# A change to a kernel

A Trainium2 kernel in Tile. Each change is traced through the code before it is run; then its result is given, and at the end why.

## The inputs

From the reference program:

~~~python
D_MODEL = 1024
BATCH = 1
SEQ = 512
DEPTH = 2
N_MEM = 256
HEAD_DIM = 64
ROPE_DIM = HEAD_DIM // 4
ROPE_THETA = 500000.0
RMS_EPS = 1e-6
N_TOK_HEADS = 12
N_MEM_HEADS = 4
MIX_WIDTH = (N_TOK_HEADS + N_MEM_HEADS) * HEAD_DIM
MEM_Q = N_MEM_HEADS * HEAD_DIM
D_FF = ((8 * D_MODEL // 3 + 255) // 256) * 256
Q_BLOCK = 128
DSA_KV_RANK = 128
DSA_NOPE = HEAD_DIM - ROPE_DIM
IDX_HEADS = 8
IDX_DIM = 64
DSA_TOPK_MAX = 256
DSA_COLS = [N_TOK_HEADS * HEAD_DIM, DSA_KV_RANK, ROPE_DIM,
            IDX_HEADS * IDX_DIM, IDX_DIM, IDX_HEADS, MEM_Q]
NSA_GROUPS = 2
NSA_HPG = N_TOK_HEADS // NSA_GROUPS
CMP_LEN = 32
CMP_STRIDE = 16
CMP_HIDDEN = 128
SLC_LEN = 64
SLC_TOP_MAX = 16
WIN = 512
NSA_Q_BLOCK = 64
FORCE_SCORE = 1e9
NSA_KV = NSA_GROUPS * HEAD_DIM
NSA_COLS = [N_TOK_HEADS * HEAD_DIM, NSA_KV, NSA_KV, NSA_KV, NSA_KV, NSA_KV, NSA_KV,
            N_TOK_HEADS * 3, MEM_Q]
N_A = (DEPTH + 1) // 2
N_B = DEPTH // 2
N_MIXERS = 2
N_GLA_LAYERS = (DEPTH + 1) // 2
def setup_inputs(seed=0):
    out = dict(first_inputs(seed))
    for name, value in second_inputs(seed + 1).items():
        if name != "x":
            out[name + "_2"] = value
    return out
def setup_inputs(seed=0):
    import zlib
    import numpy as np
    out = dict(_drawn_inputs(seed))
    spreads = {}
    factors = {'mem_norm': 8.0,
     'dsa_ckv_norm': 4.453,
     'nsa_cmp_pos_k': 64.0,
     'gla_b_gate_up_2': 8.0,
     'swa_sinks_2': 8.0,
     'ffn_norm': 3.913,
     'nsa_cmp_pos_v': 5.606,
     'nsa_cmp_k_w1': 4.038,
     'nsa_cmp_k_w2': 3.84}
    for name, (base, spread) in spreads.items():
        noise = np.random.default_rng([zlib.crc32(name.encode()), seed]).standard_normal(out[name].shape)
        drawn = base * np.exp(spread * noise) if base else spread * noise
        out[name] = __import__('jax').numpy.asarray(drawn.astype(out[name].dtype))
    for name, factor in factors.items():
        out[name] = (out[name] * factor).astype(out[name].dtype)
    return out
~~~

## The kernel

This version passes the check below. Parts that the changes do not touch are left out, as marked.

~~~python
import functools
from contextlib import ExitStack
import numpy as np
import concourse.bass as bass
import concourse.tile as tile
from concourse import mybir
from concourse._compat import with_exitstack
F32 = mybir.dt.float32
F32R = mybir.dt.float32r
AF = mybir.ActivationFunctionType
ALU = mybir.AluOpType
AX = mybir.AxisListType
P = 128
S = 512
D = 1024
KC = 8
# ... lines 17 to 33 left out
ALL = slice(0, S)
HALVES = (slice(0, 256), slice(256, 512))
G_ATTN, G_MEM, G_FFN, G_FIN, G_MIXPRE, G_MIXPOST, G_MLPPRE, G_MLPPOST = 0, 2, 4, 6, 7, 9, 11, 13
G_BOUT = 15
G_BIN = 16
def _consts():
# ... lines 40 to 46 left out
    ang = np.arange(S, dtype=np.float64)[:, None] * inv[None, :]
# ... lines 48 to 52 left out
    tok = np.arange(S).reshape(NB, P).T
# ... lines 54 to 61 left out
def run(fs):
    for f in fs:
        f()
# ... lines 65 to 70 left out
def mesh(a, b):
    out = []
    weave([functools.partial(out.append, f) for f in a], ([functools.partial(out.append, f) for f in b], 0, 1))
    return out
def weave(main, *fills):
    n, at = len(main), [0] * len(fills)
    for i, f in enumerate(main):
        f()
        for j, (fs, a, b) in enumerate(fills):
            while at[j] < len(fs) and (i + 1 - a * n) * len(fs) >= (at[j] + 1) * (b - a) * n:
                fs[at[j]]()
                at[j] += 1
    for j, (fs, a, b) in enumerate(fills):
        run(fs[at[j]:])
class Core:
# ... lines 86 to 95 left out
    def uid(self, s):
        self.n += 1
        return f"{s}_{self.n}"
    def blk(self, shape, dt, name):
        return self.bp.tile(list(shape), dt, tag="blk", name=self.uid(name))
    def pair(self, name):
        return self.blk([P, 2, S], F32R, name)
    def sm(self, shape, tag, bufs, dt=F32):
        return self.sp.tile(list(shape), dt, tag=tag, name=self.uid(tag), bufs=bufs)
    def lt(self, shape, tag, bufs, dt=F32):
        return self.lp.tile(list(shape), dt, tag=tag, name=self.uid(tag), bufs=bufs)
    def t2(self, shape=(P, S), dt=F32):
        return self.sm(shape, "t2", 3, dt)
    def t4(self, shape=(P, S), dt=F32):
        return self.sm(shape, "sm_s", 6, dt)
    def fd(self, shape=(P, S), dt=F32):
        return self.sm(shape, "fd", 2, dt)
    def t1(self, shape=(P, 256), dt=F32):
        return self.sm(shape, "t1", 4, dt)
    def psum(self, tag, dt=F32):
# ... lines 116 to 118 left out
        if tag == self.more:
            self.nm += 1
            if self.nm % (2 if tag == "acc" else 3) == 0:
                tag = "more"
        return self.pp.tile([P, 512], dt, tag=tag, name=self.uid(tag), bufs=1 if tag in ("acc", "more") else 2)
# ... lines 124 to 128 left out
    def acc(self):
        return self.psum("acc")
# ... lines 131 to 152 left out
    def sums(self, srcs, sl=ALL, scale=None):
        acc = self.sm([P, S], "rb", 2)
        if scale is None:
            for h in HALVES:
                if sl.start <= h.start and h.stop <= sl.stop:
                    self.sums_in(srcs(h), acc[:, h])
        else:
            for c, x in enumerate(srcs):
                o = self.t2() if c else acc
                self.A.activation(o[:, sl], x, AF.Square, scale=scale(c))
                if c:
                    self.V.tensor_tensor(acc[:, sl], acc[:, sl], o[:, sl], ALU.add)
        return self.sums_out(sl, acc)
    def sums_in(self, pairs, out, st=None, last=True):
        st = {} if st is None else st
        for x in pairs:
            o = self.t2([P, 2, 256])
            self.A.activation(o, x, AF.Square)
            if "a" in st:
                self.V.tensor_tensor(st["a"], st["a"], o, ALU.add)
            else:
                st["a"] = o
        if last:
            self.V.tensor_tensor(out, st["a"][:, 0], st["a"][:, 1], ALU.add)
    def sums_out(self, sl, acc):
        ps = self.gm()
        for b in range(sl.start // P, sl.stop // P):
            self.T.matmul(ps[:, b:b + 1], acc[:, b * P:(b + 1) * P], self.ones[:, 0:1], start=True, stop=True)
        return ps[:, sl.start // P:sl.stop // P]
    def rsqrt(self, v, n):
        s = self.sm([P, 16], "rs_s", 2)
        y = self.sm([P, 16], "rsq", 6)
        t = self.sm([P, 16], "rs_t", 2)
        self.A.activation(s[:, :n], v, AF.Sqrt)
        self.V.reciprocal(y[:, :n], s[:, :n])
        self.V.tensor_tensor(t[:, :n], y[:, :n], y[:, :n], ALU.mult)
        self.V.scalar_tensor_tensor(t[:, :n], t[:, :n], -0.5, v, ALU.mult, ALU.mult)
        self.V.scalar_tensor_tensor(y[:, :n], t[:, :n], 1.5, y[:, :n], ALU.add, ALU.mult)
        return y[:, :n]
    def meanv(self, ssum, n, dim, mul=None):
        v = self.sm([P, 16], "mv", 4)[:, :n]
        if mul is None:
            self.V.tensor_scalar(v, ssum, 1.0 / dim, EPS, ALU.mult, ALU.add)
        else:
            self.V.scalar_tensor_tensor(v, ssum, 1.0 / dim, mul, ALU.mult, ALU.mult)
            self.V.tensor_scalar(v, v, EPS, None, ALU.add)
        return v
    def rms(self, sl=ALL, srcs=None):
        srcs = srcs or self.xp
        n = (sl.stop - sl.start) // P
        return self.rsqrt(self.meanv(self.sums(srcs, sl), n, D), n)
    def xp(self, sl):
        return [self.x[:, c:c + 2, sl] for c in range(0, KC, 2)]
    def bcast(self, y, nb=NB, out=None):
        n = nb * P
        dg = self.t2()
        self.V.tensor_tensor(dg[:, :n].rearrange("p (b t) -> p b t", t=P),
                             self.ident[:, None, :].to_broadcast([P, nb, P]),
                             y[:, :, None].to_broadcast([P, nb, P]), ALU.mult)
        ps = self.gm()
        self.T.matmul(ps[:, :n], self.ones, dg[:, :n], start=True, stop=True)
        if out is None:
            out = self.sm([P, S], "rb", 2)[:, :n]
        self.A.activation(out, ps[:, :n], AF.Copy)
        return out
    def act_of(self, gain, sl=ALL, into=None):
        out = into or [self.pair("act") for _ in range(KC)]
        run(self.act_steps(gain, sl, out))
        return out
    def act_steps(self, gain, sl, out):
        return [lambda c=c: self.scaled(gain, sl, c, out[c][:, 0, sl], out[c][:, 1, sl]) for c in range(KC)]
    def act_half(self, gain, sl):
        ts = [self.blk([P, 2, 2, 256], F32R, "ah") for _ in range(4)]
        out = [(ts[c // 2][:, c % 2, 0], ts[c // 2][:, c % 2, 1]) for c in range(KC)]
        for c, o in enumerate(out):
            self.scaled(gain, sl, c, *o)
        return out
    def scaled(self, gain, sl, c, hi, lo):
        self.A.activation(hi, self.x[:, c, sl], AF.Copy, scale=gain(c))
        self.V.scalar_tensor_tensor(lo, self.x[:, c, sl], gain(c), hi.bitcast(F32), ALU.mult, ALU.subtract)
    def xs(self, sl=ALL):
        return [self.x[:, c, sl] for c in range(KC)]
    def gain(self, col, c):
        return self.gains[:, col * KC + c:col * KC + c + 1]
    def gainf(self, col):
        return lambda c: self.gain(col, c)
# ... lines 239 to 263 left out
    def tm_outer(self, act, ws, width):
        ps = [self.ps() for _ in range(NB)]
        for k in range(KC):
            for b, o in enumerate(ps):
# ... lines 268 to 270 left out
    def tr4(self, srcs, tag="gm"):
        ps = self.psum(tag, F32R)
        for j, x in enumerate(srcs):
# ... lines 274 to 297 left out
    def k_stack(self, src, out):
# ... lines 299 to 302 left out
        for i, st in enumerate((sh, sl)):
# ... lines 304 to 308 left out
    def rope(self, x, nh, eng=None, b0=0):
        e, nb = eng or self.G, x.shape[1]
        wide = lambda t, n: t[:, b0:b0 + nb, None, :].to_broadcast([P, nb, nh, n])
        t, u = (self.t1([P, nb, nh, 16]) for _ in range(2))
# ... lines 313 to 315 left out
        e.tensor_tensor(x[:, :, :, 0:16], t, u, ALU.add)
# ... lines 317 to 320 left out
    def softmax(self, sc, p, bias, m, z):
        self.V.tensor_tensor_reduce(p, sc, bias, -SCALE, 3.0e38, ALU.add, ALU.min, accum_out=m)
# ... lines 323 to 337 left out
        ps = self.psum("tr")
# ... lines 339 to 342 left out
    def causal_tasks(self, qk, half, biases, gate, done, last, engs):
        v = {}
        def task(blocks):
# ... lines 346 to 353 left out
            def softmax():
                w["p"] = self.t4()
                w["z"] = self.sm([P, 2], "sm_z", 6)
                m = self.sm([P, 2], "sm_m", 4)
                for i, (b, s) in enumerate(zip(blocks, cols)):
                    self.softmax(w["sc"][:, s], w["p"][:, s], biases[b], m[:, i:i + 1], w["z"][:, i:i + 1])
            def norm():
                r = self.sm([P, 2], "nm_r", 6)
                self.V.reciprocal(r[:, :nb], w["z"][:, :nb])
                for i, (b, s) in enumerate(zip(blocks, cols)):
# ... lines 364 to 393 left out
    def pv(self, acc, parts, start, stop):
        n = len(parts)
        def one(i, e):
            v, p, t0 = parts[i]
            return self.T.matmul(acc[e * 64:e * 64 + 64, t0:t0 + p[e].shape[-1]], v[e], p[e],
# ... lines 399 to 404 left out
    def causal_parts(self, half, vals, ps):
        if half == 0:
            return [((vals(c),) * 2, [p[:, s] for p in ps], c * P) for c, s in enumerate((slice(0, 256), slice(256, 384)))]
        return [((vals(c),) * 2, [p[:, c, t:] for p in ps], t) for c, t in enumerate((0, 0, 0, P))]
    def cat_pair(self, cat, j, pair, sl=ALL):
        self.split(pair, cat[j][:, 0, sl], cat[j][:, 1, sl])
    def mem_steps(self, layer, out):
# ... lines 412 to 415 left out
        def load(i):
            raw = self.wraw().rearrange("p (c t) -> p c t", c=4)
            hi, lo = (self.blk([P, 4, 256], F32R, "ma") for _ in range(2))
            self.nc.sync.dma_start(raw, self.a["memT"][:, 4 * i:4 * i + 4])
            if first:
                self.sums_in([raw[:, c:c + 2] for c in (0, 2)], sq[:, 0:256], st, i == 1)
            for c in range(4):
                g = self.gain(G_MEM + layer, 4 * i + c)
# ... lines 424 to 426 left out
        def stats():
            sl = slice(0, 256)
            r = self.rsqrt(self.meanv(self.sums_out(sl, sq), 2, D), 2)
            self.V.tensor_copy(self.mr, r)
            self.bcast(self.mr, 2, self.mrb)
        sq, st = first and self.sm([P, S], "rb", 2), {}
# ... lines 433 to 446 left out
        def values():
            pv = [self.gm(), self.gm()]
            for i in range(2):
                w = self.wunit(self.a["w_memv"][layer][:, i * 1024:(i + 1) * 1024], 1024, self.G)
                for c, ps in enumerate(pv):
# ... lines 452 to 457 left out
            for c, ps in enumerate(pv):
                self.A.activation(vt[:, c], ps[:, :256].rearrange("p (h d) -> p h d", h=4), AF.Copy,
                                  scale=self.mr[:, c:c + 1])
        return ([lambda i=i: load(i) for i in range(2)] + ([stats] if first else [])
                + [lambda u=u: keys(u) for u in range(2)] + [values])
    def mem_tasks(self, kv, cat, half):
        tasks = []
        for j in range(2):
            accs, buf = {}, {}
            tasks += [self.mem_task(kv, cat, j, half, i, accs, buf) for i in range(2)]
        return tasks
    def mem_task(self, kv, cat, j, half, i, accs, buf):
        w = {}
        b = 2 * half + i
        def s0():
            w["sc"] = sc = self.psum("ps")
            for e in range(2):
                kt = kv["k"][j]
                self.scores(cat[6 + j][:, e], b, (kt[:, 0, e], kt[:, 1, e]), 256, sc[:, e * 256:e * 256 + 256])
        def softmax():
            sc = w["sc"]
            m = self.sm([P, 2], "mm_m", 4)
            w["z"] = z = self.sm([P, 2], "mm_z", 6)
# ... lines 481 to 486 left out
        def norm():
            r = self.sm([P, 2], "nm_r", 6)
            self.V.reciprocal(r, w["z"])
            for e in range(2):
                self.normalize(w["p"][:, e * 256:e * 256 + 256], r[:, e:e + 1], None, "G")
        def trans():
            w["ps"] = self.transposes(w["p"], 512)
        def s2():
            if i == 0:
                buf["b"] = self.blk([P, 4, 256], F32, "pt")
            self.pt_copy(buf["b"][:, :, i * P:(i + 1) * P], w["ps"].rearrange("p (c t) -> p c t", t=P))
        def s3():
            if i == 0:
                return
            accs["a"] = acc = self.acc()
            self.pv(acc, [([kv["v"][0][:, c, 2 * j + e] for e in range(2)],
                           [buf["b"][:, 2 * e + c] for e in range(2)], 0) for c in range(2)], True, True)
        def s4():
            if i:
                self.pair_half(accs["a"], cat, 6 + j, half)
        return s0, softmax, norm, trans, s2, s3, s4
    def pair_half(self, acc, cat, j, half):
        self.cat_pair(cat, j, acc[:, 0:256], slice(half * 256, half * 256 + 256))
    def proj(self, cat, w, sl, evac, tag="any", eng=None):
        def step(u):
            wu, ps = self.wunit(w[u], eng=eng), self.psum(tag)[:, sl]
            self.gemm_fm(cat, [wu], [ps], sl)
            evac(u, ps)
        return [functools.partial(step, u) for u in range(KC)]
    def feed(self, nh, chunk, w_down, out):
        groups, hid = _groups(nh), {}
        def up(gi, act, sl=ALL, tag="any", eng=None):
            def step(i, j):
                t = hid.setdefault((gi, i), None) or self.pair("hid")
                hid[gi, i] = t
                chunk(j, t, act, sl, tag, eng)
            return [functools.partial(step, i, j) for i, j in enumerate(groups[gi])]
        def down(gi, sl=ALL):
            gk = len(groups[gi])
            nper = 8 // gk
            def step(u):
                w = self.wunit(w_down[groups[gi][0] + u])
                for i in range(nper):
                    ps = self.ps()[:, sl]
                    for k in range(gk):
                        s = slice((i * gk + k) * P, (i * gk + k + 1) * P)
                        self.mm3(ps, (w[0][:, s], w[1][:, s]), self.part(hid[gi, k], sl), k == 0, k == gk - 1)
                    out(u * nper + i, ps, sl, gi == 0)
            return [functools.partial(step, u) for u in range(KC // nper)]
        return up, down, len(groups) - 1
    def hidden(self, sl):
        return (self.t1(), self.t1()) if sl.stop - sl.start <= 256 else (self.t4(), self.t4())
    def glu(self, layer, cat):
        h0, h1 = HALVES
        gain = self.gainf(G_FFN + layer)
        w_in, w_o, v = self.a["w_ffn"][layer], self.a["w_o"][layer], {}
        def add(n, ps, sl):
            self.V.tensor_tensor(self.x[:, n, sl], ps, self.x[:, n, sl], ALU.add)
        def chunk(j, o, act, sl, tag, eng):
            ws = [self.wunit(w_in[u], eng=eng) for u in (j, FF1 + j)]
            if sl == ALL:
                outs = [self.psum(tag), self.psum(tag)]
            else:
                ps = self.psum(tag)
                outs = [ps[:, 0:256], ps[:, 256:512]]
            for w, ps in zip(ws, outs):
                self.gemm_fm(act, [w], [ps], sl)
            t, u = self.hidden(sl)
            self.V.tensor_tensor(t, outs[0], v["rb"][:, sl], ALU.mult)
            self.A.activation(t, t, AF.Silu)
            self.V.tensor_tensor(u, outs[1], v["rb"][:, sl], ALU.mult)
            self.G.tensor_tensor(u, u, t, ALU.mult)
            self.split(u, o[:, 0, sl], o[:, 1, sl], eng)
        up, down, last = self.feed(FF1, chunk, self.a["w_down"][layer], lambda n, ps, sl, first: add(n, ps, sl))
        def stats(sl):
            if sl == h0:
                v["rb"] = self.sm([P, S], "rb", 2)
            self.bcast(self.rms(sl), 2, v["rb"][:, sl])
        ah = []
        def first():
            ah.extend(self.act_half(gain, h0))
# ... lines 568 to 579 stand in the diff
                run(down(gi - 1))
            run(down(last))
        return fill, rest
    def post_steps(self, m, ss, gcol, sl, r2=None):
        nb = (sl.stop - sl.start) // P
        v = {}
        def stats():
            v["y"] = y = self.post_norm(ss(), sl, r2)
            for i, t in enumerate(m()):
                if i % 2:
                    self.V.tensor_scalar(t, t, y[:, i:i + 1], None, ALU.mult)
                else:
                    self.A.activation(t, t, AF.Copy, scale=y[:, i:i + 1])
        def group(i):
            ps = self.gm()
            n = nb * P
            for c in range(2):
                for j, t in enumerate(m()):
                    f = slice((2 * i + c) * P, (2 * i + c + 1) * P)
                    self.T.transpose(ps[:, c * n + j * P:c * n + (j + 1) * P], t[:, f], self.ident)
            for c in range(2):
                x = self.x[:, 2 * i + c, sl]
                self.V.scalar_tensor_tensor(x, ps[:, c * n:(c + 1) * n], self.gain(gcol, 2 * i + c), x, ALU.mult, ALU.add)
        return stats, group
    def post_norm(self, ss, sl, r2):
        nb = (sl.stop - sl.start) // P
        b = slice(sl.start // P, sl.stop // P)
        ssum = self.sm([P, 16], "pns", 2)[:, :nb]
        self.V.tensor_tensor(ssum, ss[:, b, 0], ss[:, b, 1], ALU.add)
        if r2 is None:
            return self.rsqrt(self.meanv(ssum, nb, D), nb)
        r4 = self.sm([P, 16], "pn4", 2)[:, :nb]
        self.V.tensor_tensor(r4, r2[:, b], r2[:, b], ALU.mult)
        y = self.rsqrt(self.meanv(ssum, nb, D, r4), nb)
        self.V.tensor_tensor(y, y, r2[:, b], ALU.mult)
        return y
    def square_sum(self, src, out):
        self.A.activation(self.t2(), src, AF.Square, accum_out=out)
    def tok_unit(self, w, parts, outs, blocks, start, stop):
        for b, ps in zip(blocks, outs):
            for j, x in enumerate(parts):
                self.mm3(ps, self.part(x, slice(b * P, (b + 1) * P)), [y[:, j * 512:(j + 1) * 512] for y in w],
                         start and j == 0, stop and j == len(parts) - 1)
    def mixer_out(self, layer, cat, w, bias, nxt, tag="any", eng=None):
        h0, h1 = HALVES
        gain = self.gainf(G_MLPPRE + layer)
        w_up, w_down, mt, v = self.a["w_up"][layer], self.a["w_down2"][layer], {}, {}
        blocks = lambda sl: range(sl.start // P, sl.stop // P)
        fs = lambda g: slice(g * 512, g * 512 + 512)
        def mix(sl, tag="any", eng=None):
            box = {}
            def step(u):
                g = u // 4
                if u == 0:
                    mt[sl.start] = [self.blk([P, D], F32, "m") for _ in blocks(sl)]
                if u % 4 == 0:
                    box["ps"] = [self.psum(tag) for _ in blocks(sl)]
                wu = self.wunit(w[u], eng=eng)
                self.tok_unit(wu, cat[2 * (u % 4):2 * (u % 4) + 2], box["ps"], blocks(sl), u % 4 == 0, u % 4 == 3)
                if u % 4 < 3:
                    return
                for b, m, ps in zip(blocks(sl), mt[sl.start], box["ps"]):
                    if bias is None:
                        self.square_sum(ps, v["ss"][:, b, g:g + 1])
                        self.A.activation(m[:, fs(g)], ps, AF.Copy)
                    else:
                        self.V.tensor_tensor(m[:, fs(g)], ps, v["bias"][:, fs(g)], ALU.add)
                        self.square_sum(m[:, fs(g)], v["ss"][:, b, g:g + 1])
            return [functools.partial(step, u) for u in range(KC)]
        def both(group, b):
            out = []
            for i in range(KC // 2):
                out += [functools.partial(group, i)] + b[i * 2:(i + 1) * 2]
            return out
        def post(sl):
            stats, group = self.post_steps(lambda: mt[sl.start], lambda: v["ss"], G_MIXPOST + layer, sl)
            return [stats] + both(group, self.act_steps(gain, sl, v["act"]))
        def chunk(j, o, act, sl, tag, eng):
            w, ps = self.wunit(w_up[j], eng=eng), self.psum(tag)[:, sl]
            self.gemm_fm(v["act"], [w], [ps], sl)
# ... lines 660 to 665 left out
        def up(gi, sl=ALL):
            def step(i):
                t = hid.setdefault((gi, i), None) or self.pair("hid")
                hid[gi, i] = t
                chunk(4 * gi + i, t, None, sl, "any", None)
            return [functools.partial(step, i) for i in range(4)]
        def down(gis, sl=ALL):
            box = {}
            def step(g, n):
# ... lines 675 to 677 left out
                if n == 0:
                    box["ps"] = [self.ps() for _ in blocks(sl)]
                tail = nxt is None and sl == h1 and g == 1 and n >= 2 * len(gis) - 2
# ... lines 681 to 683 left out
                for b, ps in zip(blocks(sl), box["ps"]):
# ... lines 685 to 692 left out
                    else:
                        self.V.tensor_tensor(o, ps, o, ALU.add)
                    if gi == last:
                        self.square_sum(o, v["fss"][:, b, g:g + 1])
                        if nxt is None:
                            self.V.scalar_tensor_tensor(o, o, v["r2"][:, b:b + 1], v["gain"][:, fs(g)],
# ... lines 699 to 702 left out
        def rows(name, i):
            t = self.blk([P, D], F32, name)
            self.nc.sync.dma_start(t, self.a["rows"][:, i])
            return t
        v["act"] = [self.pair("act") for _ in range(KC)]
        v["ss"], v["fss"] = (self.sm([P, NB, 2], t, 1) for t in ("mss", "fss"))
        if bias is not None:
            v["bias"] = rows("bias", bias)
        fill = mix(h0, tag, eng)
        def x_rows():
            v["xt"] = [self.blk([P, D], F32, "xt") for _ in range(NB)]
# ... lines 714 to 719 left out
        def result_of(bs):
            n, b = len(bs), slice(bs[0], bs[-1] + 1)
            va = self.sm([P, 16], "pns", 2)[:, :n]
            self.V.tensor_tensor(va, v["fss"][:, b, 0], v["fss"][:, b, 1], ALU.add)
            self.V.tensor_tensor(va, va, v["r4"][:, b], ALU.mult)
            self.V.tensor_scalar(va, va, EPS, None, ALU.add)
            y = self.rsqrt(va, n)
            for i, b in enumerate(bs):
                for g in range(2):
                    o = v["xt"][b][:, fs(g)]
                    self.V.scalar_tensor_tensor(o, v["f"][b][:, fs(g)], y[:, i:i + 1], o, ALU.mult, ALU.add)
                    self.nc.sync.dma_start(self.a["out"][b][:, fs(g)], o)
        def rest():
            weave(mix(h1), (post(h0), 0, 0.8))
            weave(up(0, h0) + up(1, h0), (post(h1), 0, 0.5))
            run(up(0, h1))
            run(up(1, h1))
            r = self.rms()
            r2 = self.sm([P, 16], "mlp_r2", 2)
            self.V.tensor_tensor(r2[:, :NB], r, r, ALU.mult)
            if nxt is None:
                v["r2"], v["r4"] = r2, self.sm([P, 16], "pn4", 2)
                self.V.scalar_tensor_tensor(v["r4"][:, :NB], r2[:, :NB], 1.0 / D, r2[:, :NB], ALU.mult, ALU.mult)
            f = v["f"] = [self.blk([P, D], F32, "f") for _ in range(NB)]
            run(down([0]))
            if nxt is None:
                v["gain"] = rows("gain", 1)
                weave(up(2), (x_rows(), 0, 1))
            for gi in range(2, last + 1):
                if nxt is not None or gi > 2:
                    run(up(gi))
                if gi < last:
                    run(down([gi - 1]))
            late = []
            for sl in HALVES:
                weave(down([last - 1, last], sl), (late, 0, 0.8))
                if nxt is None:
                    late = [lambda: result_of(list(blocks(h0)))] if sl == h0 else []
                else:
                    stats, group = self.post_steps(lambda sl=sl: [f[b] for b in blocks(sl)], lambda: v["fss"],
                                                   G_MLPPOST + layer, sl, r2)
                    late = [stats] + both(group, nxt(sl))
            return late
        return fill, rest
    def start(self, first=0):
# ... lines 765 to 767 left out
        self.x = self.cp.tile([P, KC, S], F32, name="x")
# ... lines 769 to 799 left out
    def layer0(self):
# ... lines 801 to 806 left out
        qx = [self.blk([P, NB, 256], F32, "qx") for _ in range(2)]
        for b in range(NB):
            self.evac_to(ms, 216, rstd)(b, p0[b])
        for g in range(2):
            run(self.tm_steps(act, w[1 + g], 256, self.evac_to(qx[g], 256, rstd), ("gm", "any", "gm", "gm"), b0=1))
        self.V.tensor_copy(self.identr, self.ident)
        qT, tqs, odd = [None] * KC, [None] * 4, {}
        qi = [self.pair("qi") for _ in range(4)]
        ki, kk, vv = self.pair("ki"), self.pair("kk"), self.lt([P, NB, 64], "vv", 1)
# ... lines 816 to 822 left out
        def logits(b, h):
# ... lines 824 to 832 left out
            elif h % 2:
                self.G.tensor_tensor(r[:, :n], r[:, :n], wh.to_broadcast([P, n]), ALU.mult)
                self.G.tensor_tensor(odd[b], odd[b], r[:, :n], ALU.add)
            else:
                self.V.scalar_tensor_tensor(biases[b], r[:, :n], wh, biases[b] if h else self.bias[b],
                                            ALU.mult, ALU.add)
            if h == 7:
                self.V.tensor_tensor(biases[b], biases[b], odd[b], ALU.add)
# ... lines 841 to 847 left out
        def shared():
# ... lines 849 to 854 left out
            r = self.rsqrt(self.meanv(ss[:, :4], 4, 128), 4)
# ... lines 856 to 875 left out
        def stacks(g):
# ... lines 877 to 879 left out
            def heads():
                dst.extend(self.pair("qT") for _ in range(2))
# ... lines 882 to 889 left out
            logs.append(self.stack_steps([(qx[g][:, b], b, qi[2 * g:2 * g + 2]) for g in range(2)], "ps")
                        + [part(logits, b, h) for h in range(8)])
# ... lines 892 to 894 left out
        run(q3[:2] + mem[:2])
        fill = q3[2:] + mesh(mem[2:], stacks(3)) + q_steps(0)
        run(logs[0])
        weave([part(top, 1, i) for i in range(16)], (logs[1] + logs[2] + [shared], 0, 1),
# ... lines 899 to 901 left out
        st = steps(mem + heads[0] + heads[1], self.OFFS)
        n0 = len(mem) + len(heads[0]) + self.OFFS[-1]
        fill, rest = self.glu(0, qT)
        weave(st[:n0], (mesh(q_steps(1), stacks(0)), 0, 0.27), (mesh(q_steps(2), stacks(1)), 0.27, 0.4),
              (stacks(2), 0.4, 0.55), ([part(top, b, i) for b in (2, 3) for i in range(16)], 0, 0.75))
        weave(st[n0:], (fill, 0, 1))
        rest()
    def dsa_tasks(self, j, qT, kk, vv, biases, half):
        ps, out = [], []
        def products(p):
            ps.append(p)
            if len(ps) == 2:
                self.accs[j, half] = acc = self.acc()
                self.pv(acc, self.causal_parts(half, lambda c: vv[:, c], ps), True, True)
# ... lines 916 to 919 left out
    def pair_last(self, cat, j, half):
        return lambda: self.pair_half(self.accs.pop((j, half)), cat, j, half)
    def layer1(self):
        self.more, self.evacs = "gm", "AAV"
        act = self.act_of(self.gainf(G_ATTN + 1))
        w1 = [self.blk([P, 8, P], F32, "w1") for _ in range(4)]
        for i, t in enumerate(w1):
# ... lines 927 to 930 left out
        pc = [self.ps() for _ in range(2)]
        self.gemm_fm(act, ws, pc)
        rstd = self.rms()
        rb = self.bcast(rstd)
        kcs = self.blk([P, 2, S], F32, "kcs")
        for i in range(2):
            self.V.tensor_tensor(kcs[:, i], pc[i], rb, ALU.mult)
        tk = [self.blk([P, NB, 256], F32, "tk") for _ in range(2)]
# ... lines 939 to 945 left out
        def gates():
            self.A.activation(gf, gf, AF.Exp, scale=-1.0)
            self.V.tensor_scalar(gf, gf, 1.0, None, ALU.add)
# ... lines 949 to 956 left out
        def keys(br):
            self.rope(tk[br][:, :, 0:128].rearrange("p b (g d) -> p b g d", d=64), 2)
            kT.append([self.pair("kT") for _ in range(2)])
# ... lines 960 to 962 left out
        def prep(g):
# ... lines 964 to 966 left out
            def heads():
                dst.extend(self.pair("qT") for _ in range(2))
# ... lines 969 to 985 left out
        weave(main, (self.compress(kcs, w1, w2, kcm, vcm) + [spread], 0, 0.3), ([lambda br=br: keys(br) for br in range(2)], 0.3, 0.5),
# ... lines 987 to 990 left out
        st = steps(mem + heads[0] + heads[1], self.OFFS)
        n0 = len(mem) + len(heads[0]) + self.OFFS[-1]
        fill, rest = self.glu(1, qT)
        weave(st[:n0], (prep(1), 0, 0.25), (prep(2), 0.25, 0.55))
        weave(st[n0:], (fill, 0, 1))
        rest()
    def compress(self, kcs, w1, w2, kcm, vcm):
        def step(i):
            kc4 = kcs[:, i].rearrange("p (n c t) -> p t n c", c=8, t=2)
            st = [self.t2([P, 2, 32, 8]) for ab in range(2)]
            for g in range(2):
                for par in range(2):
                    for ab in range(2):
                        pos = self.pos[g * 64:g * 64 + 64, i, par, ab * 8:ab * 8 + 8]
                        (self.G if ab else self.V).tensor_tensor(
                            st[ab][par * 64:par * 64 + 64, g], kc4[g * 64:g * 64 + 64, par],
                            pos[:, None, :].to_broadcast([64, 32, 8]), ALU.add)
# ... lines 1008 to 1013 left out
            t, u = (self.t1([P, 2, 32]) for _ in range(2))
# ... lines 1015 to 1017 left out
            self.V.tensor_scalar(t, t, 0.044715, 1.0, ALU.mult, ALU.add)
            self.V.tensor_tensor(t, t, y, ALU.mult)
            self.A.activation(t, t, AF.Tanh, scale=0.7978845608028654)
            self.V.tensor_scalar(t, t, 0.5, 0.5, ALU.mult, ALU.add)
# ... lines 1022 to 1038 left out
    def cmp_steps(self, g, tqs, kcm, gate, cTs):
# ... lines 1040 to 1046 left out
        def probs():
# ... lines 1048 to 1059 left out
            self.V.tensor_tensor(s, s, wide(self.cmpb), ALU.add)
# ... lines 1061 to 1064 left out
            self.V.tensor_reduce(m, s, AX.X, ALU.add)
# ... lines 1066 to 1069 left out
        def trans():
# ... lines 1071 to 1073 left out
            cTs[g] = cT = self.blk([P, S], F32, "cT")
            self.A.activation(cT, pt, AF.Copy)
        return [functools.partial(queries, i) for i in range(2)] + [probs], trans
    def nsa_tasks(self, j, qT, kT, vT, cTs, vz, gate, half):
        g, out = j // 3, []
        t = slice(half * 256, half * 256 + 256)
        def products(br, ps, p):
# ... lines 1081 to 1083 left out
            parts = self.causal_parts(half, lambda c: vT[br][:, c, g], ps)
            if br == 0:
                self.accs[j, half] = self.acc()
            else:
                parts.append(([vz[:, (2 * j + e) % 4, g] for e in range(2)], [cTs[j // 2][:, t]] * 2, 0))
            self.pv(self.accs[j, half], parts, br == 0, br == 1)
# ... lines 1090 to 1098 left out
    def layer2(self):
        self.more = "acc"
# ... lines 1101 to 1107 left out
        V.tensor_scalar(vv[:, 0:4], self.sums(self.xp), 1.0 / D, EPS, ALU.mult, ALU.add)
        s2 = self.sums(self.xs(), scale=self.gainf(G_FIN))
        e1 = self.sm([P, 16], "pn4", 2)[:, :4]
        V.tensor_scalar(e1, vv[:, 0:4], EPS, None, ALU.mult)
        V.scalar_tensor_tensor(vv[:, 4:8], s2, 1.0 / D, e1, ALU.mult, ALU.add)
        r = self.lt([P, 8], "r12", 1)
        V.tensor_copy(r, self.rsqrt(vv, 8))
        r1, r12 = r[:, 0:4], r[:, 4:8]
        rb = self.bcast(r12)
        rb1 = self.bcast(r1)
# ... lines 1118 to 1120 left out
        def v_evac(h):
            ts = [self.blk([P, 2, 2, 256], F32R, "v") for _ in range(2)]
# ... lines 1123 to 1133 left out
        pq, pk = self.acc(), self.acc()
# ... lines 1135 to 1145 left out
        la = [self.blk([P, 2, S], F32, "la") for _ in range(2)]
        ge = [self.blk([P, 2, S], F32, "ge") for _ in range(2)]
# ... lines 1148 to 1168 left out
        weave(gates, (v_steps(1), 0, 1))
        def final(c):
            t = self.t2()
            self.G.tensor_tensor(t, self.x[:, c], rb1, ALU.mult)
            self.A.activation(self.x[:, c], t, AF.Copy, scale=self.gain(G_FIN, c))
        finals = [functools.partial(final, c) for c in range(KC)]
        cat = []
        cur = self.gla_decay(0, la, rb)
        self.gla_qk(cur, pq, pk)
        prev = []
        for h in range(4):
            fill, nxt = [], {}
            if h < 3:
                fill = [lambda h=h: nxt.update(self.gla_decay(h + 1, la, rb))]
# ... lines 1183 to 1191 left out
            weave(prev + self.gla_steps(cur, vp.pop(h)), (fill, 0, 1))
            prev = [lambda cur=cur, h=h: cat.extend(self.gla_out(cur, sgs.pop(h), "gm" if h == 3 else "any"))]
            cur = nxt
        run(prev)
        def nxt(sl):
            self.act = self.act or [self.pair("act") for _ in range(KC)]
            return self.act_steps(self.gainf(G_MIXPRE + 1), sl, self.act)
        fill, rest = self.mixer_out(0, cat, self.a["w_glao"], None, nxt)
        run(fill)
        self.late = rest()
    def gla_decay(self, h, la, rb):
        V, st = self.V, {}
        st["dec"] = dec = self.lt([P, NB, 2], "dec", 2)
        st["db"] = db = self.lt([P, NB], "decb", 2)
        ps = self.ps()
# ... lines 1207 to 1209 left out
        st["e"], st["ki"], st["qd"] = (self.t4(), self.t4(),
                                       self.blk([P, S], F32, "qd"))
        e, ki = st["e"], st["ki"]
        self.A.activation(e, ps, AF.Exp)
        self.A.activation(ki, ps, AF.Exp, scale=-1.0)
        V.tensor_copy(dec, e[:, 63::64].rearrange("p (b c) -> p b c", c=2))
        V.tensor_tensor(db, dec[:, :, 0], dec[:, :, 1], ALU.mult)
        V.tensor_tensor(e, e, rb, ALU.mult)
        V.tensor_tensor(ki, ki, rb, ALU.mult)
# ... lines 1219 to 1227 left out
    def gla_steps(self, st, vs):
        V, kx, ki, qd, dec, db = self.V, st["e"], st["ki"], st["qd"], st["dec"], st["db"]
        at, ke, qs = self.pair("at"), self.pair("ke"), self.pair("qs")
# ... lines 1231 to 1258 left out
        def block(b):
            if b % 2 == 0:
                os.append(self.acc())
# ... lines 1262 to 1266 left out
            if b < NB - 1:
# ... lines 1268 to 1272 left out
                else:
                    V.scalar_tensor_tensor(sn, state[-1][0], db[:, b:b + 1], pd[:, :256], ALU.mult, ALU.add)
# ... lines 1275 to 1280 left out
    def gla_out(self, st, sg, tag):
        r = self.rsqrt(self.meanv(st["ss"][:, :4], 4, 256), 4)
        cat = [self.pair("cat") for _ in range(2)]
# ... lines 1284 to 1289 left out
        for c in range(2):
            self.split(pts[c], cat[c][:, 0], cat[c][:, 1])
        return cat
    def layer3(self):
# ... lines 1294 to 1296 left out
        rb = self.lt([P, S], "rb", 1)
        kh = [self.pair("kh") for _ in range(2)]
        vv = self.blk([P, NB, 2, 64], F32, "vv")
        qT = [None] * KC
        outs = [self.psum(t) for t in ("ps", "tr", "ps", "tr", "tr", "acc")]
        def unit(u, sl):
            self.gemm_fm(act, [self.wunit(w[u])], [outs[u][:, sl]], sl)
        stats = lambda sl: self.bcast(self.rms(sl), 2, rb[:, sl])
        late, self.late = self.late, []
        for sl in HALVES:
            weave([functools.partial(unit, u, sl) for u in range(6)], (late + [lambda sl=sl: stats(sl)], 0, 0.6))
            late = []
        bias = lambda u: self.gains[:, G_BIN * KC + u:G_BIN * KC + u + 1]
        def queries(j, ps):
            t = self.t2()
            self.V.tensor_tensor(t, ps, rb, ALU.mult)
            qT[j] = self.pair("qT")
            for e in range(2):
# ... lines 1315 to 1318 left out
                self.V.scalar_tensor_tensor(st[ro], t[r], bs, st[r].bitcast(F32), ALU.add, ALU.subtract)
# ... lines 1320 to 1331 left out
        run(q4[:-1])
        for u in range(2):
            t, f = self.t2(), self.t2()
            self.V.tensor_tensor(t, outs[u], rb, ALU.mult)
            self.V.tensor_scalar(f, t, bias(u), None, ALU.add)
# ... lines 1337 to 1353 left out
        st = steps([self.swa_task(j, 2 * half + i, qT, kh, vv, bufs, ns)
                    for half in range(2) for j in range(KC) for i in range(2)], self.OFFS)
        n0 = 2 * KC + self.OFFS[-1]
        fill, rest = self.mixer_out(1, qT, self.a["w_swao"], 0, None, "gm", self.G)
        weave(st[:n0], (q4[-1:] + [f for j in range(5, KC) for f in q_steps(j)], 0, 0.58))
        weave(st[n0:], (fill, 0, 1))
        run(rest())
    def swa_task(self, j, b, qT, kh, vv, bufs, ns):
# ... lines 1362 to 1369 left out
        def softmax():
            sc = w["sc"]
            w["z"] = z = self.sm([P, 2], "mm_z", 6)
            m = self.sm([P, 2], "mm_m", 4)
            w["p"] = p = self.t4()
            for e in range(2):
                h = 2 * j + e
                o = slice(e * 256, e * 256 + n)
                self.V.tensor_tensor_reduce(p[:, o], sc[:, o], self.swa[:, 256 - n:256], -SCALE, ns[:, h:h + 1],
                                            ALU.add, ALU.min, accum_out=m[:, e:e + 1])
                self.A.activation(p[:, o], p[:, o], AF.Exp, bias=m[:, e:e + 1], scale=-1.0, accum_out=z[:, e:e + 1])
            w["sk"] = sk = self.lt([P, 2], "sk", 4)
            self.G.tensor_tensor(sk, self.sinks[:, 2 * j:2 * j + 2], m, ALU.add)
            self.A.activation(sk, sk, AF.Exp)
        def norm():
            self.G.tensor_tensor(w["z"], w["z"], w["sk"], ALU.add)
            r = self.sm([P, 2], "nm_r", 6)
# ... lines 1387 to 1401 left out
        def s3():
# ... lines 1403 to 1405 left out
            self.accs[j, half] = acc = self.acc()
            self.pv(acc, [((vv[:, c, g],) * 2,
# ... lines 1408 to 1414 left out
def body(ctx, tc, a, layers=(0, 1, 2, 3), ffn=True):
# ... lines 1416 to 1420 left out
    run(k.late)
# ... lines 1422 to 1443 left out
def pack(i):
# ... lines 1445 to 1447 left out
    o["xT"] = np.ascontiguousarray(f("x")[0].T.reshape(KC, P, S).transpose(1, 0, 2))
# ... lines 1449 to 1457 left out
    for n, v in enumerate(gains):
# ... lines 1459 to 1467 left out
    for n, k in enumerate(("nsa_cmp_pos_k", "nsa_cmp_pos_v")):
# ... lines 1469 to 1472 left out
    o["w_dsa"] = _tm(np.concatenate([dsa[:, 1424:1488], dsa[:, 1488:1496], dsa[:, 768:896], dsa[:, 896:912],
                                     np.zeros((D, 40), np.float32), dsa[:, 912:1424], dsa[:, 0:768],
# ... lines 1475 to 1485 left out
    o["w_o"] = np.stack([_fm(f("w_o")[l]) for l in range(2)])
# ... lines 1487 to 1497 left out
    o["rows"] = np.ascontiguousarray(np.broadcast_to(
        np.stack([f("swa_b_out_2")[0], f("ln_mlp_post_2")[1]]).reshape(1, 2, D), (P, 2, D)))
    return o
def kernel(**inputs):
# ... lines 1502 to 1510 left out
    args["out"] = nc.dram_tensor("out_0_dram", (NB, P, D), F32, kind="ExternalOutput").ap()
# ... lines 1512 to 1514 left out
    return np.ascontiguousarray(r.results[0]["out_0_dram"].reshape(S, D))[None]
~~~

## The check

Each version is built for the chip and then run in the instruction-level simulator with its race detector on. The run must end, and the outputs must be finite and agree with the reference within bounds. A version can fail by a data race, a semaphore race, a deadlock, NaN or inf, wrong values, a read of memory that it has not written, or a refusal by the build. The simulator fills memory that was never written with NaN and refuses most reads of bytes that still belong to an earlier tile. Tile gives a tile its slot at its first write; tiles of one tag take their slots in the order in which the code first writes them, while other ready work may be reordered; a deadlock over slots is found when the kernel is built. The race detector takes semaphore waits and drains, with what follows from them, as order. Queue order serves between TensorE's matmuls and transposes, except in the row-tile case below; on another engine it does not order a compute instruction's write after an earlier compute instruction's read, whatever the distance. It also counts as data races, when nothing orders them, two engines on one PSUM bank and 32-partition quadrant, reads included; two matmuls from different row tiles of one tiling mode into one bank and quadrant; and two Pool instructions in which different Q7 cores both read or both write the same 16 partitions, the cores being counted from each operand's start partition. A wait on an engine's compute instruction covers its earlier compute instructions. Most reads of SBUF or PSUM bytes last written under another tensor's name are refused, padding included.

## Change 1, to the kernel above

~~~diff
--- before.py
+++ after.py
@@ -568,12 +568,26 @@
             stats(h0)
         fill = (self.proj(cat, w_o, h0, lambda u, ps: add(u, ps, h0), "gm", self.G) + [first]
                 + up(0, ah, h0, "gm", self.G))
+        def late_half():
+            act = [self.pair("act") for _ in range(KC)]
+            acc, st = self.sm([P, S], "rb", 2), {}
+            parts = self.act_steps(gain, h1, act)
+            for c, f in enumerate(self.proj(cat, w_o, h1, lambda u, ps: add(u, ps, h1))):
+                f()
+                if c:
+                    parts[c - 1]()
+                if c % 2 == 0 and c:
+                    self.sums_in([self.x[:, c - 2:c, h1]], None, st, False)
+            parts[KC - 1]()
+            self.sums_in([self.x[:, KC - 2:KC, h1]], acc[:, h1], st)
+            def stats():
+                r = self.rsqrt(self.meanv(self.sums_out(h1, acc), 2, D), 2)
+                self.bcast(r, 2, v["rb"][:, h1])
+            return act, stats
         def rest():
-            run(self.proj(cat, w_o, h1, lambda u, ps: add(u, ps, h1)))
-            act = [self.pair("act") for _ in range(KC)]
-            weave(up(1, ah, h0), (self.act_steps(gain, h1, act) + [lambda: stats(h1)], 0, 0.8))
-            weave(up(0, act, h1), (self.act_steps(gain, h0, act), 0, 1))
-            run(up(1, act, h1))
+            act, stats1 = late_half()
+            weave(up(0, act, h1), ([stats1], 0, 0.5), (self.act_steps(gain, h0, act), 0, 1))
+            run(up(1, act))
             run(down(0))
             for gi in range(2, last + 1):
                 run(up(gi, act))
~~~

### Trace

1. The hunk, in diff order:
   - `late_half()` is new. It creates eight `pair("act")` tiles (tag `blk`), one `rb` tile `acc`, and a dict `st`.
   - Its loop interleaves the eight `proj(cat, w_o, h1, ...)` steps with `parts[c - 1]()` (act, columns h1) and with partial `sums_in` on `self.x[:, c - 2:c, h1]`, which use `t2` tiles.
   - After the loop come `parts[KC - 1]()` and a closing `sums_in` into `acc[:, h1]`.
   - Its inner `stats()` does `sums_out`, `meanv`, `rsqrt`, and a `bcast` into `v["rb"][:, h1]`.
   - `rest()` loses the plain proj run, `up(1, ah, h0)` with its woven `stats(h1)`, and `run(up(1, act, h1))`.
   - `rest()` gains `weave(up(0, act, h1), ([stats1], 0, 0.5), (act_steps(gain, h0, act), 0, 1))` and `run(up(1, act))`.

2. The interleave in `late_half`: does any part read a residual chunk before the proj step that updates it?
   - At c=0 only `f()` runs, and adds into `x[:, 0, h1]`.
   - At c=1, `f()` updates chunk 1, then `parts[0]` reads chunk 0.
   - At c=2, chunk 2 is added, `parts[1]` runs, and `sums_in` squares `x[:, 0:2, h1]`, both finished.
   - At c=4 it takes 2:4, and at c=6 it takes 4:6.
   - At c=7, `parts[6]` runs. After the loop `parts[7]` runs and the last `sums_in` takes 6:8.
   - All eight chunks are squared once and each is read after its add. This closes on `if c % 2 == 0 and c:`.

3. The partial sums: is `out=None` ever written?
   - The early calls pass `last=False`, so `if last:` skips the write. The last call uses the default `last=True` and `acc[:, h1]`.
   - `st["a"]` is set by the first call and added to by the next three. It is a [P, 2, 256] F32 tile, and the final add of `[:, 0]` and `[:, 1]` gives 256 columns, the width of h1.
   - The operands are SBUF on both ACT and Vector.
   - Tag `t2` has three slots: the running sum holds one and each new `o` takes another. No printed line in the loop holds two more. Slots suffice.

4. The new `stats` body: are the widths right?
   - `sums_out(h1, acc)` runs b = 2, 3 with `acc[:, 256:384]` and `acc[:, 384:512]`, both written by step 3, and returns `ps[:, 2:4]`.
   - `meanv(..., 2, D)` and `rsqrt(..., 2)` match n = 2.
   - `bcast(r, 2, v["rb"][:, h1])` writes 256 columns from `ps[:, :256]`.
   - This is what `stats(h1)` computed through `rms`, so the body itself is sound.

5. Tag `rb` has two slots.
   - `v["rb"]` holds one from `stats(h0)` on. The accumulator of `stats(h0)` is read last by its `sums_out`, so it is released.
   - The new `acc` takes the other slot at its first write, at the end of `late_half`. `bcast` with `out` given asks for no `rb`. No cycle arises here.

6. Tag `blk`: can the eight `act` tiles, now first written while `cat` is still being read, produce a deadlock?
   - `act[0]` is first written at c=1, while proj steps 1 to 7 still read all of `cat`.
   - If no slot is free, `act[0]` waits for `cat` or `ah` to be released. The last read of `ah` is in `up(0, ah, h0)`, in the earlier fill, because `up(1, ah, h0)` is gone.
   - The remaining proj steps need weight tiles and a PSUM tile. No printed line of `proj` asks for `blk`, and other ready work may be reordered past a waiting write.
   - The pool size and the body of `wunit` are left out, so the total cannot be formed. The printed lines show no cycle.

7. The weave in `rest()`: is `v["rb"][:, h1]` written before `up(0, act, h1)` reads it?
   - Each step of `up(0, act, h1)` calls `chunk(j, t, act, h1, ...)`. That runs `self.V.tensor_tensor(t, outs[0], v["rb"][:, sl], ALU.mult)` with sl = 256:512, and again for `outs[1]`.
   - The writer is the `bcast` in `stats1`, which is a fill, not part of main.
   - `weave` executes `f()` first in each trip, and only then tests `(i + 1 - a * n) * len(fs) >= (at[j] + 1) * (b - a) * n`. With one fill, a = 0 and b = 0.5, the test is i + 1 >= 0.5n.
   - `_groups` is left out. For n = 4, trip i=0 gives 1 >= 2, false. Trip i=1 gives 2 >= 2, true, so `stats1` runs after two chunk steps. For n = 8 it runs after four. For n = 1 it runs after the only step.
   - For every n, main step 0 is traced before `stats1`.

8. Could the h1 half of that tile have been written earlier, under the same name?
   - `v["rb"]` is created in `stats(sl)` only `if sl == h0`, then filled by `bcast(self.rms(sl), 2, v["rb"][:, sl])`, which is columns 0 to 255.
   - `first()` calls `stats(h0)` alone. The old writer of h1 was `[lambda: stats(h1)]`, woven into `up(1, ah, h0)`, whose steps read only `v["rb"][:, h0]`. That weave is removed.
   - The only writer left is `stats1`, so columns 256 to 511 carry no write from this tile when step 0 reads them.

9. Does Tile's dependency tracking rescue the order?
   - Dependencies follow the traced order of accesses. The later `bcast` write becomes a write after the earlier read, so the write waits for the read. No edge runs the other way, and reordering cannot move the write ahead of that read.
   - The tile has a slot from its h0 write, so the read has an address.
   - Tag `rb` is shared with earlier [P, S] tiles, such as the accumulators of `sums`. The bytes of h1 therefore belong to an earlier tile or were never written. Either read fails the check: the first is refused by the simulator, and the second is a read of memory that was not written, whose bytes hold NaN.

10. Remaining places:
    - The `act_steps(gain, h0, act)` fills write the h0 halves of `act` while `up(0, act, h1)` reads only the h1 halves.
    - `run(up(1, act))` uses `sl == ALL` with two PSUM tiles and `t4` temporaries. It reads both halves of `rb` and of `act` after all the fills, and creates whole group-1 `hid` tiles. It introduces no further fault.
    - Group 0 of `hid` gets h0 from `up(0, ah, h0)` and h1 here, before `down(0)`.

11. Weighing:
    - The certain fault is the one in steps 7 to 9. The first chunk of `up(0, act, h1)` multiplies by `v["rb"][:, h1]` before `stats1` has written it, on every schedule and for every group size. It is met in layer 0's `rest()`.
    - The slot pressure of step 6 is only a possibility, and it would be met at build time.
    - The forecast is a refused read of bytes that this tile never wrote.

Verdict before the run: it reads memory that it has not written, or goes out of bounds (chance of passing: 3 in 100).

### Result

The version read memory that it had not written, or went out of bounds.

~~~text
RuntimeError: Attempt to read data for sbuf tensor rb_672_3097 (id: 490) accessed memory that's uninitialized
~~~

## Trying a fix

Step 7 found it: rb_672_3097 (id 490) is most likely the `v["rb"]` tile, whose columns 256 to 511 the first `up(0, act, h1)` chunk reads before `stats1` writes them. The repair makes `stats1` the first main step of the weave.

~~~diff
--- before.py
+++ after.py
@@ -587,5 +587,5 @@
         def rest():
             act, stats1 = late_half()
-            weave(up(0, act, h1), ([stats1], 0, 0.5), (self.act_steps(gain, h0, act), 0, 1))
+            weave([stats1] + up(0, act, h1), (self.act_steps(gain, h0, act), 0, 1))
             run(up(1, act))
             run(down(0))
~~~

Now `bcast` fills the h1 half of `v["rb"]` before any h1 chunk is traced, so Tile makes those reads wait for it. No tile is added; one `gm` tile and one `t2` tile are only asked for earlier. The refused read came from the simulator, so the slots of the failing version had already passed the build. A small risk remains from slot order and from a fault that the stopped run hid. Chance of passing: 90 in 100.

The patched version passed the check.

The run confirms that the early read of the h1 columns was the fault and that no second one lay behind it; the patched version was not run on a chip. The patch cures it and gives up only the placing of `stats1` between chunk steps. The forecast's "one `gm` tile" is wrong: `sums_out` and `bcast` each ask for one, so two are asked for earlier, along with the small tiles of `meanv` and `rsqrt`. No other printed place needs the repair.

## Why change 1 failed

`weave` calls `f()` before it tests any fill, and Tile orders conflicting accesses as the code traces them. A write that stands in a fill can therefore only wait for a read in the first main step.

In the kernel before the change, `stats(h1)` was woven into `up(1, ah, h0)`, which reads only the h0 columns, and was finished before `up(0, act, h1)` began.

A chip would be harmed too: the code fixes the order, so the multiply would use whatever bytes lay there, giving wrong hidden values (not run).

The trace in hindsight. Step 7 decided it, by running `weave` by hand and seeing that "main step 0 is traced before `stats1`" for every length; step 8 showed that no other writer of the h1 columns remained.

Step 6 rested on the left-out pool size and `wunit`. The patched version keeps the early `act` tiles and passes, so that doubt is settled. The message calls the bytes of step 9 uninitialized.

To carry over. When a producer is moved into a `weave` fill, check that no main step traced before it reads its output: this `weave` runs at least the first main step before any fill, and Tile takes the traced order of accesses to the same bytes as given.
